# A change to a kernel

A Trainium2 kernel in Tile for eight cores. Each change is traced through the code before it is run; then its result is given, and at the end why.

## The inputs

From the reference program:

~~~python
D_MODEL = 1024
BATCH = 1
SEQ = 256
DEPTH = 2
N_META = 16
EPS = 1e-6
MASK_VALUE = -1e30
SWA_HEADS = 8
SWA_KV_HEADS = 2
SWA_HEAD_DIM = 64
SWA_WINDOW = 128
SWA_BLOCK = 128
MLA_HEADS = 8
MLA_Q_LORA = 384
MLA_KV_LORA = 256
MLA_NOPE_DIM = 64
MLA_ROPE_DIM = 32
MLA_V_DIM = 64
MLA_QUERY_BLOCK = 128
ROPE_THETA = 10000.0
ATTN_ALIGN = 128
ATTN_SPLITS = (SWA_HEADS * SWA_HEAD_DIM, SWA_KV_HEADS * SWA_HEAD_DIM, SWA_KV_HEADS * SWA_HEAD_DIM,
               MLA_Q_LORA, MLA_KV_LORA, MLA_ROPE_DIM)
ATTN_IN = sum(ATTN_SPLITS)
ATTN_MIX = SWA_HEADS * SWA_HEAD_DIM + MLA_HEADS * MLA_V_DIM
GLA_HEADS = 4
GLA_KEY_DIM = D_MODEL // 2
GLA_VALUE_DIM = D_MODEL
GLA_HEAD_K = GLA_KEY_DIM // GLA_HEADS
GLA_HEAD_V = GLA_VALUE_DIM // GLA_HEADS
GLA_GATE_RANK = 16
GLA_GATE_TAU = 16.0
GLA_CHUNK = 64
GLA_SPLITS = (GLA_KEY_DIM, GLA_KEY_DIM, GLA_VALUE_DIM, GLA_VALUE_DIM, GLA_GATE_RANK)
GLA_IN = sum(GLA_SPLITS)
PEER_N_KEYS = 128
PEER_EXPERTS = PEER_N_KEYS ** 2
~~~

The reference program's inputs, by name, type and shape, before any split over the cores:

~~~text
x: bfloat16 [1, 256, 1024]
meta_tokens: bfloat16 [16, 1024]
attn_norm: bfloat16 [1, 1024]
attn_w_in: bfloat16 [1, 1024, 1440]
mla_q_norm: bfloat16 [1, 384]
mla_w_uq: bfloat16 [1, 384, 768]
mla_kv_norm: bfloat16 [1, 256]
mla_w_ukv: bfloat16 [1, 256, 1024]
swa_sinks: bfloat16 [1, 8]
attn_w_out: bfloat16 [1, 1024, 1024]
gla_norm: bfloat16 [1, 1024]
gla_w_in: bfloat16 [1, 1024, 3088]
gla_w_gate: bfloat16 [1, 16, 512]
gla_b_gate: bfloat16 [1, 512]
gla_out_norm: bfloat16 [1, 256]
gla_w_out: bfloat16 [1, 1024, 1024]
ffn_norm: bfloat16 [2, 1024]
peer_w_query: bfloat16 [2, 1024, 1024]
peer_sub_keys: bfloat16 [2, 2, 128, 64]
peer_u: bfloat16 [2, 16384, 1024]
peer_v: bfloat16 [2, 16384, 1024]
final_norm: bfloat16 [1024]
~~~

## The kernel

This version passes the check below. Parts that the changes do not touch are left out, as marked.

~~~python
import ml_dtypes
import numpy as np
import concourse.bass as bass
from concourse import mybir
from concourse.kernels.custom_comms.mesh import tile_mesh_allgather_device, tile_mesh_alltoall_device
F32, BF, U32, I32 = mybir.dt.float32, mybir.dt.bfloat16, mybir.dt.uint32, mybir.dt.int32
KEEP = -129
ACT = mybir.ActivationFunctionType
ALU = mybir.AluOpType
AX = mybir.AxisListType
G = [list(range(8))]
EPS = 1e-6
NEG = -1e30
_ALL = ("core_a", "core_b", "hbm")
def input_shard_spec():
    return {
        "mla_w_uq": (None, None, _ALL),
        "mla_w_ukv": (None, None, _ALL),
        "swa_sinks": (None, _ALL),
        "gla_w_gate": (None, None, ("core_a", "core_b")),
        "gla_b_gate": (None, ("core_a", "core_b")),
        "gla_out_norm": (None, ("hbm",)),
        "peer_u": (None, _ALL, None),
        "peer_v": (None, _ALL, None),
    }
# ... lines 26 to 52 left out
def kernel(tc, ins, outs, dbg=None):
    nc = tc.nc
    V, S, P, GP = nc.vector, nc.scalar, nc.tensor, nc.gpsimd
# ... lines 56 to 58 left out
    def D(name, ap):
        if dbg is not None and name in dbg:
            GP.dma_start(out=dbg[name][tuple(slice(0, n) for n in ap.shape)], in_=ap)
    ET = mybir.EngineType
    with (tc.sbuf_pool(name="sb", bufs=1) as sb, tc.psum_pool(name="ps", bufs=1) as psp,
# ... lines 64 to 66 left out
        def enter(name):
            leave()
            cm = tc.tile_pool(name=name, bufs=1, reuse_waits="tile")
            stage.append(cm)
            cur[0] = cm.__enter__()
        def leave():
            if stage:
                stage.pop().__exit__(None, None, None)
                cur[0] = None
        PERS = {"tb", "gst0", "gst", "gv0", "gv", "identf", "iot", "ones", "onef", "epst", "wi", "wg_b", "wgf", "hT0", "h1", "h3",
                "p0h2", "p1h2", "p0xa", "glxa", "p1xa", "ue"}
        def t(shape, dt, name, tag=None, bufs=None):
            kw = {"tag": tag or name}
            if bufs:
                kw["bufs"] = bufs
            pool = sb if name in PERS or name.startswith(("un", "skr", "skT", "wq", "uT", "vt", "wout")) else cur[0]
            return pool.tile(shape, dt, name=name, **kw)
        def ps(shape, name, tag="mm", bufs=3, dt=F32):
            return psp.tile(shape, dt, name=name, tag=tag, bufs=bufs)
# ... lines 86 to 113 left out
        def grow(ap, n):
            nonlocal row
            GP.dma_start(out=gst[row:row + n, :], in_=ap)
            row += n
            return row - n
# ... lines 119 to 126 left out
        NG = row
# ... lines 128 to 151 left out
        def after(x, y):
            tc.add_manual_dep(x.ins, y.ins.name, mybir.DependencyInfo(mybir.DependencyClass.Sync, mybir.DependencyReason.DATA), reason="load pacing")
        class Loads:
            def __init__(self, gate, win=2):
                self.q = [gate] * win
            def go(self, out, in_):
                d = nc.sync.dma_start(out=out, in_=in_)
                g = self.q.pop(0)
                if g is not None:
                    after(d, g)
                self.q.append(d)
        def load_rows(L, dst, src, step, i0=0, i1=None):
            for i in range(i0, i1 or dst.shape[1], step):
                L.go(dst[:, i:i + step], src[i * 128:(i + step) * 128, :].rearrange("(a p) c -> p a c", p=128))
        class Tiles:
            def __init__(self, name, src):
                self.name, self.src, self.buf = name, src, {}
            def load(self, L, i0, i1):
                for i in range(i0, i1, 2):
                    b = self.buf[i // 2] = t([128, 2, 1024], BF, f"vt{self.name}{i}", tag=f"vt{i // 2}")
                    L.go(b[:], self.src[i * 128:(i + 2) * 128, :].rearrange("(a p) c -> p a c", p=128))
            def __getitem__(self, i):
                return self.buf[i // 2][:, i % 2, :]
        class Flip:
            def __init__(self, l, ne=0):
                self.ne, self.l, self.i, self.k = ne, l, 0, 0
                self.src = ins["peer_u"][l]
                self.un = Tiles(f"u{l}", self.src)
                self.uT = t([128, 16, 8, 128], BF, f"uT{l}", tag="uT")
                if ne:
                    self.ue = t([128, ne, 1024], BF, "ue")
                self.pp = {}
            def early(self, L, i0, i1):
                load_rows(L, self.ue, self.src, 2, i0, i1)
            def load(self, L, i0, i1):
                self.un.load(L, i0, i1)
            def turn(self, tag="tr", bufs=2):
                if self.i == 16:
                    return
                i = self.i
                self.i += 1
                src = self.ue[:, i] if i < self.ne else self.un[i]
                pp = self.pp[i] = ps([128, 8, 128], f"up{self.l}_{i}", tag=tag, bufs=bufs, dt=BF)
                for d in range(8):
                    P.transpose(pp[:, d, :], src[:, d * 128:(d + 1) * 128], idb)
            def take(self, eng="H"):
                if self.k == self.i:
                    return
                i = self.k
                self.k += 1
                pp = self.pp.pop(i)
                if eng == "H":
                    eng = "VA"[i % 2]
                if eng == "A":
                    S.copy(self.uT[:, i], pp[:])
                else:
                    V.tensor_copy(self.uT[:, i], pp[:])
            def step(self, n=1, eng="H"):
                for _ in range(n):
                    self.turn()
                    self.take(eng)
        def drain(g):
            for _ in g:
                pass
        bc = lambda ap, n: ap.unsqueeze(2).to_broadcast([128, ap.shape[1], n])
        r8 = lambda ap: ap.rearrange("p (r t) -> p r t", r=8)
        KT = ((0, 16), (16, 128), (144, 128))
        XS = (xm, xt0, xt1)
        warm = ps([128, 512], "warm", tag="wm", bufs=1)
        for i in range(40):
            P.matmul(warm[:, 0:128], ones[:], ones[:], start=True, stop=True)
        def fill(n):
            for _ in range(n):
                P.matmul(warm[:, 0:384], ones[:], tb[:, 0:384], start=True, stop=True)
# ... lines 226 to 249 left out
        def flip_x(j):
            c0, n = KT[j]
            pp = ps([128, 8, 128], f"xp{j}", tag="tr", bufs=2, dt=BF)
            for d in range(8):
                P.transpose(pp[:, d, 0:n], XS[j][:, d * 128:(d + 1) * 128], idb[0:n, 0:n])
            return xT[:, :, c0:c0 + n], pp[:, :, 0:n]
# ... lines 256 to 279 left out
        gvp = ps([128, 48], "gvp", dt=BF)
# ... lines 281 to 285 left out
        def whi(d):
            S.activation(wh[:, d, :], w12[:, d, :], ACT.Copy, scale=gv0[:, d:d + 1])
        def wlo(d):
            return V.scalar_tensor_tensor(wl[:, d, :], w12[:, d, :], gv0[:, d:d + 1], wh[:, d, :], ALU.mult, ALU.subtract)
# ... lines 290 to 304 left out
        lsp = ps([128, 2, 34], "lsp")
        P.matmul(lsp[:], onef[:], lsd[:], start=True, stop=True)
        kc_ = t([32, 34], F32, "krc")
        V.tensor_tensor(kc_[:], kb_[0:32, :], kb_[32:64, :], ALU.add)
# ... lines 309 to 318 left out
        x0 = flip_x(0)
        fill(8)
        V.tensor_copy(x2[0], x2[1])
        V.tensor_tensor(lsend[0:32, 5, 1, :], kc_[:], lsend[0:32, 5, 0, :], ALU.subtract)
# ... lines 323 to 328 left out
        tile_mesh_allgather_device(tc, lrx[:].rearrange("p r a b t -> p r (a b t)"), lsend[:].rearrange("p a b t -> p (a b t)"),
                                   "R p f -> S p R f", replica_groups=G)
        GP.iota(iot[:], pattern=[[1, 128], [0, 16]], base=0, channel_multiplier=0, allow_small_or_imprecise_dtypes=True)
        V.tensor_copy(*x0)
        fl0 = Flip(0)
        L0 = Loads(None, 2)
        fl0.load(L0, 0, 4)
        for d in range(3, 8):
            whi(d)
        p1 = ps([128, 272], "p1")
        for d in range(8):
# ... lines 340 to 342 left out
            if d == 3:
                fl0.step(1, "A")
            P.matmul(p1[:], wh[:, d, 0:128], xT[:, d, :], start=d == 0, stop=False)
            P.matmul(p1[:], wl[:, d, 0:128], xT[:, d, :], start=False, stop=d == 7)
        wout = t([128, 8, 1024], BF, "wout0", tag="wout")
        wsrc = ins["attn_w_out"][0].rearrange("(b h p) n -> b p h n", b=2, p=64)
        fl0.load(L0, 4, 10)
        for l in range(2):
            L0.go(sk_raw[l][:], ins["peer_sub_keys"][l].rearrange("a n k -> n a k"))
        for b in range(2):
            for c in (0, 4):
                L0.go(wout[b * 64:b * 64 + 64, c:c + 4], wsrc[b, :, c:c + 4, :])
        wq0 = t([128, 8, 1024], BF, "wq0", tag="wq")
        load_rows(L0, wq0, ins["peer_w_query"][0], 2, 0, 4)
        V.tensor_copy(uq[:, :, 96:112], uq[:, :, 80:96])
        V.tensor_copy(uq[:, :, 112:128], uq[:, :, 64:80])
        def window_values(j):
            c0, n = KT[j]
            pv = ps([128, 64], f"pv{j}", tag="acc", bufs=2)
            for d in range(8):
                P.matmul(pv[:], xT[:, d, c0:c0 + 128], wh[:, d, 128:192], start=d == 0, stop=False)
                P.matmul(pv[:], xT[:, d, c0:c0 + 128], wl[:, d, 128:192], start=False, stop=d == 7)
            (V.tensor_copy if j else S.copy)(vp[0:n, 0, j, 0:64], pv[0:n, :])
        fl0.step(1, "V")
        sinkf = t([128, 1], F32, "sinkf")
        V.tensor_copy(sinkf[:], sink[:])
        osend = t([128, 8, 2, 34], BF, "osend")
        MASK = {(0, 0): (528, 0, 16), (0, 1): (0, 0, 144), (0, 2): (144, 0, 256), (1, 0): (528, 0, 16), (1, 1): (400, 16, 128), (1, 2): (400, 144, 128)}
        QO = (1, 2, 0)
        class Head:
            def __init__(self, a, qT, kT):
                self.a, self.qT, self.kT = a, qT, kT
                self.osp = None
                self.pe, self.sm, self.sp, self.mxv = {}, {}, {}, {}
            def span(self, qi):
                return ((0, 16), (0, 144), (16, 256) if self.a == 0 else (0, 272))[qi]
            def scores(self, qi):
                q0, nq = KT[qi]
                k0, nk = self.span(qi)
                m0, mo_, mn = MASK[self.a, qi]
                sp = self.sp[qi] = ps([128, 272], f"s{qi}{self.a}")
                P.matmul(sp[0:nq, 0:nk], self.qT[:, q0:q0 + nq], self.kT[:, k0:k0 + nk], start=True, stop=False)
                P.matmul(sp[0:nq, mo_:mo_ + mn], idb[:, 0:nq], tb[:, 994 + m0:994 + m0 + mn], start=False, stop=True)
            def most(self, qi):
                nq, nk = KT[qi][1], self.span(qi)[1]
                mxv = self.mxv[qi] = t([128, 1], F32, f"mxv{qi}{self.a}")
                V.tensor_reduce(mxv[0:nq], self.sp[qi][0:nq, 0:nk], AX.X, ALU.max)
            def exps(self, qi):
                a, sp, mxv = self.a, self.sp[qi], self.mxv[qi]
                nq, nk = KT[qi][1], self.span(qi)[1]
                ngv = t([128, 1], F32, f"ngv{qi}{a}")
                if a == 0:
                    V.tensor_scalar(ngv[0:nq], mxv[0:nq], sinkf[0:nq], -1.0, ALU.max, ALU.mult)
                else:
                    V.tensor_scalar(ngv[0:nq], mxv[0:nq], -1.0, None, ALU.mult)
                sm = t([128, 2], F32, f"sm{qi}{a}")
                pe = t([128, 272], F32, f"pe{qi}{a}", tag="pe", bufs=6)
                S.activation(pe[0:nq, 0:nk], sp[0:nq, 0:nk], ACT.Exp, bias=ngv[0:nq], accum_out=sm[0:nq, 0:1])
                if a == 0:
                    S.activation(sm[0:nq, 1:2], sinkf[0:nq], ACT.Exp, bias=ngv[0:nq])
                self.pe[qi], self.sm[qi] = pe, sm
            def weights(self, qi):
# ... lines 405 to 412 left out
                if a == 0:
                    V.scalar_tensor_tensor(pe[0:nq, 0:nk], pe[0:nq, 0:nk], rs[0:nq], rx[0:nq, k0:k0 + nk], ALU.mult, ALU.mult)
                else:
                    V.tensor_scalar(pe[0:nq, 0:nk], pe[0:nq, 0:nk], rs[0:nq], None, ALU.mult)
            def flip(self, qi):
# ... lines 418 to 421 left out
                js = [j for j in range(3) if k0 <= KT[j][0] < k0 + nk]
                tp = ps([128, 3, 128], f"pt{qi}{a}", tag="tr", bufs=2)
                pt = t([128, 3, 128], F32, f"ptb{qi}{a}", tag="ptb", bufs=3)
                for j in js:
# ... lines 426 to 433 left out
            def values(self, qi, js, pt):
                if self.osp is None:
                    self.osp = ps([128, 272], f"osp{self.a}", tag="acc", bufs=2)
                q0, nq = KT[qi]
                for j in js:
                    n = KT[j][1]
                    P.matmul(self.osp[:, q0:q0 + nq], vp[0:n, self.a, j, :], pt[0:n, j, 0:nq], start=j == js[0], stop=j == js[-1])
            def out(self):
                hs = slice(self.a * 64, self.a * 64 + 64)
                orl = r8(self.osp[hs, 16:272])
                omt = r8(self.osp[hs, 0:16])
                S.copy(osend[hs, :, 0, 0:32], orl)
                S.copy(osend[hs, :, 0, 32:34], omt)
                V.tensor_tensor(osend[hs, :, 1, 0:32], orl, osend[hs, :, 0, 0:32], ALU.subtract)
                return V.tensor_tensor(osend[hs, :, 1, 32:34], omt, osend[hs, :, 0, 32:34], ALU.subtract)
        def up(w, i0, n, name):
            pp = ps([128, 272], name, tag="acc", bufs=2)
            for (c0, c1, s0, s1) in ((16, 272, 0, 32), (0, 16, 32, 34)):
                for i in range(n):
                    for a in range(2):
                        P.matmul(pp[:, c0:c1], w[:, i, :], lrx[:, :, i0 + i, a, s0:s1], start=i == 0 and a == 0, stop=i == n - 1 and a == 1)
            return pp
        rx = t([128, 272], F32, "rx")
        rxr = lrx[:, :, 6].rearrange("p r a t -> p r (a t)").bitcast(F32)
# ... lines 458 to 474 left out
        hd1 = Head(1, qbT, kbT)
        fill(2)
        hd0.scores(1)
        hd0.scores(2)
# ... lines 479 to 484 left out
        S.copy(vT[64:128, :], pk[64:128, :])
        fill(2)
        hd1.scores(1)
        hd0.most(0)
# ... lines 489 to 495 left out
        f1 = hd0.flip(1)
        fill(1)
        hd1.most(2)
        hd0.weights(2)
        fl0.step(1, "A")
        hd1.exps(2)
        hd1.scores(0)
        fill(3)
        f2 = hd0.flip(2)
        fill(2)
        hd1.most(0)
        hd0.weights(0)
        hd1.exps(0)
        f0 = hd0.flip(0)
        window_values(1)
        hd1.weights(1)
# ... lines 512 to 514 left out
        fl0.step(1, "V")
        for j, (c0, n) in enumerate(KT):
            pv = ps([128, 64], f"pvb{j}", tag="mm")
            P.transpose(pv[0:n, :], vT[64:128, c0:c0 + n], identf[64:128, 64:128])
            S.copy(vp[0:n, 1, j, 64:128], pv[0:n, :])
        g1 = hd1.flip(1)
        hd0.values(1, *f1)
        g2 = hd1.flip(2)
        hd0.values(2, *f2)
        hd0.values(0, *f0)
        hd0.out()
        g0 = hd1.flip(0)
        fill(1)
        hd1.values(1, *g1)
        hd1.values(2, *g2)
        hd1.values(0, *g0)
        sent = hd1.out()
        L2 = Loads(sent)
        load_rows(L2, wq0, ins["peer_w_query"][0], 2, 4)
        fl0.load(L2, 10, 12)
        wi = t([128, 8, 528], BF, "wi")
        wg_b = t([16, 128], BF, "wg_b")
        gwin = ins["gla_w_in"][0].rearrange("(a p) c -> p a c", p=128)
        def mid0(L):
            fl0.load(L, 12, 16)
            L.go(wi[:, :, 512:528], gwin[:, :, 3072:3088])
            L.go(wg_b[:], ins["gla_w_gate"][0])
            L.go(wi[:, :, 0:128], gwin[:, :, bass.ds(pid // 2 * 128, 128)])
        fill(3)
        orx = t([128, 8, 2, 34], BF, "orx")
        tile_mesh_alltoall_device(tc, orx[:].rearrange("p r a t -> p r (a t)"), osend[:].rearrange("p r a t -> p r (a t)"), replica_groups=G)
        skT = []
        for l in range(2):
            pp = ps([128, 128], f"skp{l}", dt=BF)
            P.transpose(pp[:], sk_raw[l][:].rearrange("p a k -> p (a k)"), idb)
            st = t([128, 256], F32, f"skT{l}")
            GP.memset(st[:], 0.0)
            S.copy(st[0:64, 0:128], pp[0:64, :])
            S.copy(st[64:128, 128:256], pp[64:128, :])
            skT.append(st)
        fl0.turn()
        fl0.turn()
        fl0.turn("mm", 3)
        fl0.take("V")
        fl0.take("A")
        fl0.take("A")
        h1 = t([128, 8, 34], F32, "h1")
        for dh in range(2):
            hp = ps([128, 4, 2, 34], f"h1p{dh}", tag="acc", bufs=2)
            for d in range(4):
                for h in range(8):
                    P.matmul(hp[:, d], wout[:, h, (dh * 4 + d) * 128:(dh * 4 + d + 1) * 128], orx[:, h], start=h == 0, stop=h == 7)
            ht = t([128, 4, 34], F32, f"h1t{dh}")
            V.tensor_tensor(ht[:], hT[:, dh * 4:dh * 4 + 4], hp[:, :, 0, :], ALU.add)
            V.tensor_tensor(h1[:, dh * 4:dh * 4 + 4], ht[:], hp[:, :, 1, :], ALU.add)
        fl0.turn()
        fl0.turn()
        fl0.turn("mm", 3)
        D("h1", h1[:])
        def norm(h, g0, name, nt, low=None, t0=0, tag=None):
            def tt(shape, dt, name_):
                return t(shape, dt, name_, tag=tag and tag + name_[len(name):])
            sq = tt([128, 8, nt], F32, name + "sq")
            S.activation(sq[:], h[:, :, t0:t0 + nt], ACT.Square)
            hg = tt([128, 8, nt], F32, name + "hg")
            V.tensor_tensor(hg[:], h[:, :, t0:t0 + nt], bc(gv[:, g0:g0 + 8], nt), ALU.mult)
            sd = tt([128, nt], F32, name + "sd")
            V.tensor_reduce(sd[:], sq[:].rearrange("p d t -> p t d"), AX.X, ALU.add)
            qh = ql = None
            if low is not None:
                qh = tt([128, 8, nt], BF, name + "qh")
                S.copy(qh[:], hg[:])
                if low:
                    ql = tt([128, 8, nt], BF, name + "ql")
                    V.tensor_tensor(ql[:], hg[:], qh[:], ALU.subtract)
            sp = ps([128, nt], name + "sp")
            P.matmul(sp[:], onef[:], sd[:], start=True, stop=True)
            ln = tt([128, nt], F32, name + "ln")
            S.activation(ln[:], sp[:], ACT.Ln, bias=epst[:], scale=1.0 / 1024)
            r = tt([128, nt], F32, name + "r")
            S.activation(r[:], ln[:], ACT.Exp, scale=-0.5)
            hi = tt([128, 8, nt], BF, name + "hi")
            norm.last = V.tensor_tensor(hi[:], hg[:], r[:].unsqueeze(1).to_broadcast([128, 8, nt]), ALU.mult)
            return qh, ql, r, hi
        def gather(hi, name, nt, xa=None):
            if xa is None:
                xa = t([128, 8, 8, nt], BF, name + "xa", tag="xa", bufs=2)[:]
            tile_mesh_allgather_device(tc, xa.rearrange("p r a t -> p r (a t)"), hi[:].rearrange("p a t -> p (a t)"), "R p f -> S p R f", replica_groups=G)
            return xa
        class Route:
            def __init__(self, l, gi, q, t0, n, R, mcol, scol):
                self.gi = gi
                self.l, self.k, self.q, self.t0, self.n, self.R, self.mcol, self.scol = l, f"p{l}g{gi}", q, t0, n, R, mcol, scol
            def tk(self, shape, dt, name, bufs=2):
                return t(shape, dt, self.k + name, tag="tk" + name, bufs=bufs)
            def first(self, s):
                R = self.R
                vals, ix, rep = self.tk([128, 2, 16], F32, "v"), self.tk([128, 3, 16], U32, "ix"), self.tk([128, 256], F32, "rep")
                sps = [s[0:R, p * 128:(p + 1) * 128] for p in range(2)]
                rps = [rep[0:R, p * 128:(p + 1) * 128] for p in range(2)]
                self.vals, self.ix = vals, ix
                for step in range(5):
                    for p in range(2):
                        sp, rp, lo, hi = sps[p], rps[p], vals[0:R, p, 0:8], vals[0:R, p, 8:16]
                        if step == 0:
                            V.max(lo, sp)
                        elif step == 1:
                            V.match_replace(rp, lo, sp, -3e38)
                        elif step == 2:
                            V.max(hi, rp)
                        elif step == 3:
                            V.max_index(ix[0:R, p, 0:8], lo, sp)
                        else:
                            V.max_index(ix[0:R, p, 8:16], hi, rp)
                        yield
                self.idr = self.tk([128, 2, 16, 16], BF, "idr")
                S.copy(self.idr[0:R], ix[0:R, 0:2, :].unsqueeze(3).to_broadcast([R, 2, 16, 16]))
            def second(self):
                R, vals, ix = self.R, self.vals, self.ix
                cand, best, rep2 = self.tk([128, 16, 16], F32, "c"), self.tk([128, 16], F32, "b"), self.tk([128, 256], F32, "rep")
                V.tensor_tensor(cand[0:R], vals[0:R, 0, :].unsqueeze(2).to_broadcast([R, 16, 16]),
# ... lines 636 to 669 left out
                yield
                with nc.allow_low_precision("one nonzero term of at most 127 in each sum"):
                    V.tensor_reduce(X[0:R], em[0:R].rearrange("p a j k -> p a k j"), AX.X, ALU.add)
                yield
# ... lines 674 to 686 left out
            def spread(self):
                R, n = self.R, self.n
                gp = ps([128, 3, 16], self.k + "gp")
                for v in range(3):
                    P.matmul(gp[:, v, 0:n], self.xe[0:R, v].rearrange("p a b -> p (a b)"), tb[0:R, self.scol:self.scol + n], start=True, stop=True)
                gs = self.tk([128, 3, 16], BF, "gs")
                V.tensor_copy(gs[:, :, 0:n], gp[:, :, 0:n])
# ... lines 694 to 702 left out
            def matrix(self):
                n = self.n
                ws = t([128, 8, 16, n], BF, self.k + "ws", tag=f"ws{n}")
                wsv = ws[:].rearrange("p s i t -> p t s i")
                for c in range(0, n, 4):
                    m = min(4, n - c)
                    wp = ps([128, 4, 128], f"{self.k}wp{c}", tag="tr", bufs=2)
                    for j in range(m):
                        P.matmul(wp[:, j, :], self.Bt[:, :, c + j], self.At[:, :, c + j], start=True, stop=True)
                    S.copy(wsv[:, c:c + m], wp[:, 0:m].rearrange("p t (s i) -> p t s i", s=8))
                    yield
                self.wr = t([128, 8, 16, n], BF, self.k + "wr", tag=f"wr{n}", bufs=2 if n == 16 else 1)
                tile_mesh_alltoall_device(tc, self.wr[:].rearrange("p s i t -> p s (i t)"), ws[:].rearrange("p s i t -> p s (i t)"), replica_groups=G)
            def room(self, rider=None):
                self.rider, self.w = rider, 8 * (self.n + (rider.n if rider else 0))
                self.wv = t([128, 16, self.w], BF, self.k + "wv")
                self.wo = self.wv[:, :, 0:8 * self.n].rearrange("p i (r t) -> p i r t", r=8)
                if rider:
                    rider.wo = self.wv[:, :, 8 * self.n:].rearrange("p i (r t) -> p i r t", r=8)
                self.ys = self.slab(f"ys{self.gi}", 8 * self.w)
            def slab(self, name, size=1152):
                return t([128, size], BF, self.k + name, tag=name)[:, 0:8 * self.w].rearrange("p (s a t) -> p s a t", s=8, a=8)
            def weigh(self, ga, c):
                n = self.n
                return V.tensor_tensor(self.wo[:, c:c + 8], ga[:, c:c + 8, :, self.t0:self.t0 + n], self.wr[:, :, c:c + 8, :].rearrange("p r i t -> p i r t"), ALU.mult)
            def down(self, vt, d0, d1, w0=0, w1=None):
                w1 = w1 or self.w
                for d in range(d0, d1, 2):
                    yp = ps([128, 2, w1 - w0], f"{self.k}yp{w0}_{d}", tag="acc", bufs=2)
                    for ih in (0, 8):
                        for e in range(2):
                            for i in range(ih, ih + 8):
                                P.matmul(yp[:, e], vt[i][:, (d + e) * 128:(d + e + 1) * 128], self.wv[:, i, w0:w1],
                                         start=e == 0 and i == 0, stop=e == 1 and i == 15, skip_group_check=True)
                        if ih:
                            a = 8 * self.n
                            if w0 < a:
                                b = min(a, w1) - w0
                                S.copy(self.ys[:, :, d:d + 2, 0:self.n].rearrange("p r d t -> p d r t"), yp[:, :, 0:b].rearrange("p d (r t) -> p d r t", r=8))
                            if w1 > a:
                                S.copy(self.ys[:, :, d:d + 2, self.n:].rearrange("p r d t -> p d r t"), yp[:, :, max(a - w0, 0):].rearrange("p d (r t) -> p d r t", r=8))
                        yield
            def send(self):
                self.yr = self.slab("yr", 1152 if self.l == 0 else 1024)
                tile_mesh_alltoall_device(tc, self.yr.rearrange("p s a t -> p s (a t)"), self.ys.rearrange("p s a t -> p s (a t)"), replica_groups=G)
            def total(self, h, h2):
                n, t0 = self.w // 8, self.t0
                sp = ps([128, 8, n], self.k + "sum")
                for rr in range(8):
                    P.matmul(sp[:], idb, self.yr[:, rr], start=rr == 0, stop=rr == 7)
                return V.tensor_tensor(h2[:, :, t0:t0 + n], h[:, :, t0:t0 + n], sp[:], ALU.add)
        def peer(l, h, nt, wq, fl, g0, late, after_v, fin=None):
            nm = f"p{l}"
            qh, ql, r, hi = norm(h, g0, nm + "n", nt, low=l == 0)
            xa = gather(hi, nm, nt)
            while fl.k < fl.i:
                fl.take()
            S.preload_act_table_set("gelu_apprx_tanh_and_others")
            parts = [qh, ql] if l == 0 else [qh]
            M0 = nt == 34
            ld = []
            if M0:
                ld.append(Loads(norm.last))
                mid0(ld[0])
            vt = Tiles(f"v{l}", ins["peer_v"][l])
            qp = ps([128, 8, nt], nm + "qp", tag="acc", bufs=2)
            for hh in range(8):
                k = 0
                for d in range(8):
                    for part in parts:
                        mm = P.matmul(qp[:, hh, :], wq[:, d, hh * 128:(hh + 1) * 128], part[:, d, :], start=k == 0, stop=k == 8 * len(parts) - 1)
                        k += 1
                if M0 and hh == 3:
                    vt.load(ld[0], 0, fl.i // 2 * 2)
            groups = [(0, 16, 128, 146, 128), (16, 16, 128, 146, 128)]
            if nt == 34:
                groups.append((32, 2, 16, 274, 144))
            rt = []
            for gi, (t0, n, R, mcol, scol) in enumerate(groups):
                q = t([128, 8, n], F32, f"{nm}q{gi}")
                V.tensor_tensor(q[:], qp[:, :, t0:t0 + n], r[:, t0:t0 + n].unsqueeze(1).to_broadcast([128, 8, n]), ALU.mult)
                rt.append(Route(l, gi, q[:].rearrange("p a b -> p (a b)"), t0, n, R, mcol, scol))
            A, B = rt[0], rt[1]
            M = rt[2] if nt == 34 else None
            fl.turn()
            sab = ps([128, 2, 256], nm + "sab", tag="acc", bufs=2)
            P.matmul(sab[:, 0, :], A.q, skT[l][:], start=True, stop=True)
            P.matmul(sab[:, 1, :], B.q, skT[l][:], start=True, stop=True)
            ga = t([128, 16, 8, nt], BF, nm + "ga")
            clock = [0.0, 1.0]
            vn = [2 * len(vt.buf)]
            def acts():
                for i in range(16):
                    ap_ = ps([128, 8, nt], f"{nm}ac{i}")
                    for d in range(8):
                        mm = P.matmul(ap_[:], fl.uT[:, i, d, :], xa[:, :, d, :], start=d == 0, stop=d == 7)
                    S.activation(ga[:, i], ap_[:], ACT.Gelu_apprx_tanh)
                    more = fl.i < 16
                    fl.step(1, "A")
                    clock[1] += 0.5 * more
                    if not ld:
                        ld.append(Loads(mm))
                    L = ld[0]
                    nv = fl.i // 2 * 2
                    if nv > vn[0]:
                        vt.load(L, vn[0], nv)
                        vn[0] = nv
                    yield
            if M:
                sm_ = ps([128, 256], nm + "sm", tag="acc", bufs=2)
                P.matmul(sm_[0:16, :], M.q, skT[l][:], start=True, stop=True)
            fl.take("A")
            fl.step(1, "A")
            act = acts()
            def run(main, *others, cost=0.25):
                live = list(others)
                for _ in main:
                    clock[0] += cost
                    for g in list(live):
                        if next(g, live) is live:
                            live.remove(g)
                        else:
                            clock[0] += cost
                    while clock[1] <= clock[0]:
# ... lines 827 to 833 left out
            if M:
                run(M.first(sm_), cost=0.02)
            run(A.spread(), cost=1.45 if M else 1.3)
            am = A.matrix()
            for _ in range(2):
# ... lines 839 to 841 left out
                clock[1] += 1.7
            drain(am)
            late[0](ld[0])
            run(B.second(), cost=0.3 if M else 0.34)
            A.room()
            B.room(M)
            late[1](A.weigh(ga, 0))
            bs = B.spread()
            next(bs)
            drain(act)
            A.weigh(ga, 8)
            drain(bs)
            av = A.down(vt, 0, 8)
            bm = B.matrix()
# ... lines 856 to 859 left out
            next(av)
            drain(bm)
            h2 = t([128, 8, nt], F32, nm + "h2")
            if M:
                drain(M.second())
                next(av)
                next(av)
                next(av)
                ms = M.spread()
                next(ms)
                drain(av)
                drain(ms)
                drain(M.matrix())
                A.send()
            else:
                drain(av)
                A.send()
            S.preload_act_table_set("natural_log_exp_and_others")
            B.weigh(ga, 0)
            B.weigh(ga, 8)
            bn = 8 * B.n
            bv = B.down(vt, 0, 4, 0, bn)
            if not M:
                next(bv)
                next(bv)
                next(bv)
                A.total(h, h2)
                f0 = fin(0, h2)
                next(f0)
                next(bv)
                next(f0)
            drain(bv)
            if M:
                M.weigh(ga, 0)
                M.weigh(ga, 8)
                drain(B.down(vt, 0, 4, bn))
            bv = B.down(vt, 4, 8)
            next(bv)
            if M:
                next(bv)
                A.total(h, h2)
                f0 = fin(0, h2)
                next(bv)
                next(f0)
            else:
                drain(f0)
            drain(bv)
            B.send()
            drain(f0)
            nf = after_v()
            if nf:
                nf.step(2)
                nf.turn()
            B.total(h, h2)
            if nf:
                nf.turn()
                fill(2)
            else:
                fill(5)
                drain(fin(1, h2))
            return h2
        wgf = t([16, 128], F32, "wgf")
        nxt = {}
        def late0(L):
            nxt["fl"] = Flip(1, 8)
            L.go(wi[:, :, 128:256], gwin[:, :, bass.ds(pid // 2 * 128 + 512, 128)])
            L.go(wi[:, :, 256:384], gwin[:, :, bass.ds(pid * 128 + 1024, 128)])
            L.go(wi[:, :, 384:512], gwin[:, :, bass.ds(pid * 128 + 2048, 128)])
        def late1(gate):
            L = Loads(gate)
            nxt["fl"].early(L, 0, 8)
            nxt["wout"] = t([128, 8, 1024], BF, "wout1", tag="wout")
            nxt["wq"] = t([128, 8, 1024], BF, "wq1", tag="wq")
            load_rows(L, nxt["wout"], ins["gla_w_out"][0], 2)
            load_rows(L, nxt["wq"], ins["peer_w_query"][1], 2)
        def after_v0():
            return nxt["fl"]
        enter("peer0")
        gxt = t([128, 2176], BF, "glxa", tag="xa", bufs=2)
        gxa = [gxt[:, 0:1024].rearrange("p (r a t) -> p r a t", r=8, a=8), gxt[:, 1024:2176].rearrange("p (r a t) -> p r a t", r=8, a=8)]
        def first_half(g, h):
            _, _, _, hi = norm(h, g_gl, "gna", 16, tag="p0n")
            yield
            yield
            gather(hi, "gla", 16, gxa[0])
        h2 = peer(0, h1, 34, wq0, fl0, g_f0, (late0, late1), after_v0, first_half)
        D("h2", h2[:])
        enter("gla")
        wout1 = nxt["wout"]
        _, _, _, hi = norm(h2, g_gl, "gn", 18, t0=16)
        gather(hi, "gl", 18, gxa[1])
        fl1 = nxt["fl"]
        fl1.take("A")
        V.tensor_copy(wgf[:], wg_b[:])
        rst = t([128, 272], F32, "rst")
        V.tensor_copy(rst[:], tb[:, 402:674])
        fl1.take("V")
        gps = {}
        for name, c0, n, tag in (("ggp", 512, 16, "mm"), ("gqp", 0, 128, "mm"), ("gkp", 128, 128, "mm"), ("gvp", 256, 128, "acc"), ("grp", 384, 128, "acc")):
            pp = ps([128, 8, 34], name, tag=tag, bufs=3 if tag == "mm" else 2)
            for d in range(8):
                P.matmul(pp[0:n, :, 0:16], wi[:, d, c0:c0 + n], gxa[0][:, :, d, :], start=d == 0, stop=False, skip_group_check=True)
            gps[name] = (pp, c0, n)
        def gproj(name):
            pp, c0, n = gps[name]
            for d in range(8):
                mm = P.matmul(pp[0:n, :, 16:34], wi[:, d, c0:c0 + n], gxa[1][:, :, d, :], start=False, stop=d == 7, skip_group_check=True)
            return pp, mm
        gp_, gmm = gproj("ggp")
        L1 = Loads(gmm)
        fl1.load(L1, 8, 16)
        g1 = t([16, 272], F32, "g1")
        V.tensor_copy(r8(g1[:, 16:272]), gp_[0:16, :, 0:32])
        S.copy(r8(g1[:, 0:16]), gp_[0:16, :, 32:34])
        qp, _ = gproj("gqp")
        zp = ps([128, 272], "gzp")
        P.matmul(zp[:], wgf[:], g1[:], start=True, stop=True)
        bg = gv[:, g_bg:g_bg + 1]
        az = t([128, 272], F32, "az")
        S.activation(az[:], zp[:], ACT.Abs, bias=bg)
        ez = t([128, 272], F32, "ez")
        S.activation(ez[:], az[:], ACT.Exp, scale=-1.0)
        lz = t([128, 272], F32, "lz")
        S.activation(lz[:], ez[:], ACT.Ln, bias=1.0)
        mz = t([128, 272], F32, "mz")
        V.tensor_scalar(mz[:], zp[:], bg, 0.0, ALU.add, ALU.min)
        fl1.turn()
        fl1.turn()
        fl1.take("V")
        fl1.take("A")
        la = t([128, 272], F32, "la")
        V.tensor_tensor(la[:], mz[:], lz[:], ALU.subtract)
        bcu = t([128, 272], F32, "bcu")
        V.tensor_tensor_scan(bcu[:], rst[:], la[:], 0.0, ALU.mult, ALU.add)
        kp, _ = gproj("gkp")
        vpp, _ = gproj("gvp")
        rp, _ = gproj("grp")
        fill(5)
        rc = t([128, 256], F32, "rc")
        V.tensor_scalar(r8(rc[:]), rp[:, :, 0:32], -80.0, None, ALU.max)
        CH = ((0, 16), (16, 64), (80, 64), (144, 64), (208, 64))
        vTb = t([128, 272], BF, "vTb")
        d2 = t([128, 272], F32, "d2")
        d1 = t([128, 272], F32, "d1")
        S.activation(d2[:], bcu[:], ACT.Exp, scale=-1.0 / 16)
        S.activation(d1[:], bcu[:], ACT.Exp, scale=1.0 / 16)
        S.copy(r8(vTb[:, 16:272]), vpp[:, :, 0:32])
        S.copy(r8(vTb[:, 0:16]), vpp[:, :, 32:34])
        er = t([128, 256], F32, "er")
        S.activation(er[:], rc[:], ACT.Exp, scale=-1.0)
        l1 = t([128, 256], F32, "l1")
        S.activation(l1[:], er[:], ACT.Ln, bias=1.0)
        kdb = t([128, 272], BF, "kdb")
        V.tensor_tensor(r8(kdb[:, 16:272]), kp[:, :, 0:32], r8(d2[:, 16:272]), ALU.mult)
        V.tensor_tensor(r8(kdb[:, 0:16]), kp[:, :, 32:34], r8(d2[:, 0:16]), ALU.mult)
        qd = t([128, 256], BF, "qd")
        V.scalar_tensor_tensor(r8(qd[:]), qp[:, :, 0:32], 128 ** -0.5, r8(d1[:, 16:272]), ALU.mult, ALU.mult)
        ktp = ps([64, 4, 128], "ktp", tag="tr", bufs=2, dt=BF)
        CT = (0, 16, 80, 144, 208)
        for n, c0 in enumerate(CT[:4]):
            P.transpose(ktp[:, n, :], kdb[:, c0:c0 + 64], idb)
        vch = t([64, 5, 128], BF, "vch")
        vtp = ps([64, 5, 128], "gvtp", tag="tr", bufs=2, dt=BF)
        for n, c0 in enumerate(CT):
            P.transpose(vtp[:, n, :], vTb[:, c0:c0 + 64], idb)
        atp = ps([64, 4, 64], "atp")
        for n in range(4):
            P.matmul(atp[:, n, :], kdb[:, 16 + n * 64:80 + n * 64], qd[:, n * 64:n * 64 + 64], start=True, stop=True)
        keT = t([64, 4, 128], BF, "keT")
        V.tensor_copy(keT[:], ktp[:])
# ... lines 1030 to 1033 left out
        V.tensor_tensor(atm[:], atp[:], tb[0:64, 674:738].unsqueeze(1).to_broadcast([64, 4, 64]), ALU.mult)
        fill(2)
        up_ = ps([128, 4, 128], "gup")
        for n, (c0, m) in enumerate(CH[:4]):
            P.matmul(up_[:, n, :], keT[0:m, n, :], vch[0:m, n, :], start=True, stop=True)
        sf = t([128, 4, 128], F32, "sf")
        sbf = t([128, 4, 128], BF, "sbf")
        for n in range(4):
            c0, m = CH[n]
            dec = d1[:, c0 + m - 1:c0 + m]
            if n == 0:
                V.tensor_copy(sf[:, 0, :], up_[:, 0, :])
# ... lines 1046 to 1049 left out
        V.scalar_tensor_tensor(r8(rg[:]), rp[:, :, 0:32], gv[:, g_on:g_on + 1], r8(sg[:]), ALU.mult, ALU.mult)
        fill(3)
        op_ = ps([128, 256], "gop", tag="tr", bufs=2)
        for n in range(4):
            P.matmul(op_[:, n * 64:n * 64 + 64], vch[:, n + 1, :], atm[:, n, :], start=n == 0, stop=False, skip_group_check=True)
        for n in range(4):
            fill(1 if n else 2)
            P.matmul(op_[:, n * 64:n * 64 + 64], sbf[:, n, :], qd[:, n * 64:n * 64 + 64], start=False, stop=n == 3, skip_group_check=True)
        osq = t([128, 256], BF, "osq")
        S.activation(osq[:], op_[:], ACT.Square)
        gsd = t([128, 8, 96], BF, "gsd")
        V.tensor_tensor(gsd[:, :, 0:32], r8(op_[:]), r8(rg[:]), ALU.mult)
        ssp = ps([128, 256], "gssp")
        P.matmul(ssp[:], ones[:], osq[:], start=True, stop=True)
        V.tensor_scalar(gsd[:, :, 32:96].bitcast(I32), r8(ssp[:].bitcast(I32)), KEEP, None, ALU.bitwise_and)
        grx = t([128, 8, 96], BF, "grx")
        tile_mesh_alltoall_device(tc, grx[:], gsd[:], replica_groups=G)
        fl1.turn()
        fl1.turn()
        fl1.take("A")
        fl1.turn()
        sb2 = t([128, 4, 32], F32, "sb2")
        sav = grx[:, :, 32:96].bitcast(F32).rearrange("p (h f) t -> p h f t", f=2)
        V.tensor_tensor(sb2[:], sav[:, :, 0, :], sav[:, :, 1, :], ALU.add)
        fl1.take("V")
        rol = t([128, 4, 32], F32, "rol")
        S.activation(rol[:], sb2[:], ACT.Ln, bias=epst[:], scale=1.0 / 256)
        ro = t([128, 4, 32], F32, "ro")
        S.activation(ro[:], rol[:], ACT.Exp, scale=-0.5)
        on = t([128, 8, 32], BF, "on")
        V.tensor_tensor(on[:].rearrange("p (h f) t -> p h f t", f=2), grx[:, :, 0:32].rearrange("p (h f) t -> p h f t", f=2),
                        ro[:].unsqueeze(2).to_broadcast([128, 4, 2, 32]), ALU.mult)
        fl1.take("V")
        fill(2)
        h3p = ps([128, 8, 32], "h3p", tag="acc", bufs=2)
        for d in range(8):
            for s in range(8):
                P.matmul(h3p[:, d, :], wout1[:, s, d * 128:(d + 1) * 128], on[:, s, :], start=s == 0, stop=s == 7)
        h3 = t([128, 8, 32], F32, "h3")
        V.tensor_tensor(h3[:], h2[:, :, 0:32], h3p[:], ALU.add)
        fl1.turn()
        fl1.turn()
        D("h3", h3[:])
        enter("peer1")
        def finish(g, h):
# ... lines 1095 to 1103 left out
            for d in range(8):
                if d == 4:
                    sp = ps([16, 1], nm + "sp", tag="tr", bufs=2)
                    P.matmul(sp[:], sd[:], onef[:, 0:1], start=True, stop=True)
                P.transpose(yp[d // 4][:, d % 4, :], hg[:, d, :], identf[:])
            ln, r = tt([16, 1], F32, "ln"), tt([16, 1], F32, "r")
            S.activation(ln[:], sp[:], ACT.Ln, bias=epst[0:16], scale=1.0 / 1024)
            S.activation(r[:], ln[:], ACT.Exp, scale=-0.5)
            yo = tt([16, 8, 128], BF, "yo")
            V.tensor_scalar(yo[:, 0:4], yp[0][:], r[:], None, ALU.mult)
            S.activation(yo[:, 4:8], yp[1][:], ACT.Copy, scale=r[:])
            yield
            yall = t([128, 8, 1024], BF, ("wout_y", "wq_y")[g], tag=("wout", "wq")[g])[0:16]
            tile_mesh_allgather_device(tc, yall, yo[:].rearrange("p a b -> p (a b)"), "R p f -> S p R f", replica_groups=G)
            nc.sync.dma_start(out=outs[0][0].rearrange("(r g p) f -> g p r f", g=2, p=16)[g], in_=yall)
        peer(1, h3, 32, nxt["wq"], fl1, g_f1, (lambda L: None,) * 2, lambda: None, finish)
        leave()
~~~

## The check

Each version is built for the chip and then run in the instruction-level simulator with its race detector on. The run must end, and the outputs must be finite and agree with the reference within bounds. A version can fail by a data race, a semaphore race, a deadlock, NaN or inf, wrong values, a read of memory that it has not written, or a refusal by the build. The simulator fills memory that was never written with NaN and refuses most reads of bytes that still belong to an earlier tile. Tile gives a tile its slot at its first write; tiles of one tag take their slots in the order in which the code first writes them, while other ready work may be reordered; a deadlock over slots is found when the kernel is built.

## Change 1, to the kernel above

~~~diff
--- before.py
+++ after.py
@@ -587,7 +587,7 @@
                 if low:
                     ql = tt([128, 8, nt], BF, name + "ql")
                     V.tensor_tensor(ql[:], hg[:], qh[:], ALU.subtract)
-            sp = ps([128, nt], name + "sp")
+            sp = ps([128, nt], name + "sp", tag="tr", bufs=2)
             P.matmul(sp[:], onef[:], sd[:], start=True, stop=True)
             ln = tt([128, nt], F32, name + "ln")
             S.activation(ln[:], sp[:], ACT.Ln, bias=epst[:], scale=1.0 / 1024)
@@ -747,7 +747,7 @@
                 tile_mesh_alltoall_device(tc, self.yr.rearrange("p s a t -> p s (a t)"), self.ys.rearrange("p s a t -> p s (a t)"), replica_groups=G)
             def total(self, h, h2):
                 n, t0 = self.w // 8, self.t0
-                sp = ps([128, 8, n], self.k + "sum")
+                sp = ps([128, 8, n], self.k + "sum", tag="tr", bufs=2)
                 for rr in range(8):
                     P.matmul(sp[:], idb, self.yr[:, rr], start=rr == 0, stop=rr == 7)
                 return V.tensor_tensor(h2[:, :, t0:t0 + n], h[:, :, t0:t0 + n], sp[:], ALU.add)
@@ -904,16 +904,15 @@
             else:
                 drain(f0)
             drain(bv)
+            drain(f0)
             B.send()
-            drain(f0)
             nf = after_v()
             if nf:
                 nf.step(2)
-                nf.turn()
+                half(3)
             B.total(h, h2)
             if nf:
-                nf.turn()
-                fill(2)
+                half(2)
             else:
                 fill(5)
                 drain(fin(1, h2))
@@ -931,7 +930,6 @@
             nxt["wout"] = t([128, 8, 1024], BF, "wout1", tag="wout")
             nxt["wq"] = t([128, 8, 1024], BF, "wq1", tag="wq")
             load_rows(L, nxt["wout"], ins["gla_w_out"][0], 2)
-            load_rows(L, nxt["wq"], ins["peer_w_query"][1], 2)
         def after_v0():
             return nxt["fl"]
         enter("peer0")
@@ -942,6 +940,15 @@
             yield
             yield
             gather(hi, "gla", 16, gxa[0])
+        gps = {}
+        GP5 = [("ggp", 512, 16, "mm"), ("gqp", 0, 128, "mm"), ("gkp", 128, 128, "mm"), ("gvp", 256, 128, "acc"), ("grp", 384, 128, "acc")]
+        def half(k):
+            for _ in range(k):
+                name, c0, n, tag = GP5.pop(0)
+                pp = ps([128, 8, 34], name, tag=tag, bufs=3 if tag == "mm" else 2)
+                for d in range(8):
+                    P.matmul(pp[0:n, :, 0:16], wi[:, d, c0:c0 + n], gxa[0][:, :, d, :], start=d == 0, stop=False, skip_group_check=True)
+                gps[name] = (pp, c0, n)
         h2 = peer(0, h1, 34, wq0, fl0, g_f0, (late0, late1), after_v0, first_half)
         D("h2", h2[:])
         enter("gla")
@@ -949,17 +956,14 @@
         _, _, _, hi = norm(h2, g_gl, "gn", 18, t0=16)
         gather(hi, "gl", 18, gxa[1])
         fl1 = nxt["fl"]
+        fl1.turn()
+        fl1.turn()
+        fl1.take("V")
         fl1.take("A")
         V.tensor_copy(wgf[:], wg_b[:])
         rst = t([128, 272], F32, "rst")
         V.tensor_copy(rst[:], tb[:, 402:674])
-        fl1.take("V")
-        gps = {}
-        for name, c0, n, tag in (("ggp", 512, 16, "mm"), ("gqp", 0, 128, "mm"), ("gkp", 128, 128, "mm"), ("gvp", 256, 128, "acc"), ("grp", 384, 128, "acc")):
-            pp = ps([128, 8, 34], name, tag=tag, bufs=3 if tag == "mm" else 2)
-            for d in range(8):
-                P.matmul(pp[0:n, :, 0:16], wi[:, d, c0:c0 + n], gxa[0][:, :, d, :], start=d == 0, stop=False, skip_group_check=True)
-            gps[name] = (pp, c0, n)
+        fl1.turn()
         def gproj(name):
             pp, c0, n = gps[name]
             for d in range(8):
@@ -967,12 +971,15 @@
             return pp, mm
         gp_, gmm = gproj("ggp")
         L1 = Loads(gmm)
-        fl1.load(L1, 8, 16)
+        fl1.load(L1, 8, 12)
+        load_rows(L1, nxt["wq"], ins["peer_w_query"][1], 2)
+        fl1.load(L1, 12, 16)
         g1 = t([16, 272], F32, "g1")
         V.tensor_copy(r8(g1[:, 16:272]), gp_[0:16, :, 0:32])
         S.copy(r8(g1[:, 0:16]), gp_[0:16, :, 32:34])
         qp, _ = gproj("gqp")
-        zp = ps([128, 272], "gzp")
+        fl1.take("V")
+        zp = ps([128, 272], "gzp", tag="tr", bufs=2)
         P.matmul(zp[:], wgf[:], g1[:], start=True, stop=True)
         bg = gv[:, g_bg:g_bg + 1]
         az = t([128, 272], F32, "az")
~~~

### Trace

1. The diff, hunk by hunk.
   - `norm`: `sp` moves from tag "mm" (3 banks) to "tr" (2 banks).
   - `total`: `sp` moves likewise.
   - `peer` tail: `drain(f0)` goes before `B.send()`; one `nf.turn()` becomes `half(3)`; the second one plus `fill(2)` becomes `half(2)`.
   - `late1`: the load of `nxt["wq"]` goes; the `t(...)` call stays.
   - `gps`, `GP5`, `half` are defined before the first `peer(...)` call.
   - GLA head: two turns, two takes and a third turn; the projection loop goes.
   - After `gproj("ggp")`: loads of u rows 8–12, then wq, then u rows 12–16. One take is added, and `zp` moves to "tr".

2. PSUM total. The printed tags are "mm" 3, "tr" 2, "acc" 2 and "wm" 1, eight banks together. No bufs value changes. The moved tiles are [128,34], [128,8,18] and [128,272] F32, at most 1088 bytes, so each fits a 2 KiB bank. The bank count stays at eight.

3. Does `norm` in peer 0 find a "tr" slot? Before it stand `fl0.turn()`, `fl0.turn()`, `fl0.turn("mm", 3)`, with no take after them. Both "tr" slots therefore hold transposes, and `P.matmul(sp[:], onef[:], sd[:], ...)` needs a third. The readers are in `while fl.k < fl.i: fl.take()`, after `gather` in the code. A cycle would need a take to depend on `sp`. A take reads `pp` and writes `self.uT[:, i]`; neither comes from norm. The takes run on the vector and scalar engines, and the blocked instruction is on the tensor engine. The rule stated for slots orders only first writes within one tag; other ready work may move ahead. So the two copies can be scheduled while `sp` waits, and the slot is released. On the scalar engine `ACT.Ln` is not ready until `sp` is written, so it need not be queued in front of the copy. No cycle follows, though the order in the code is the reverse of the order needed. A gather treated as a barrier to later tracing would change this; nothing printed says that it is one.

4. The same question at peer 1. The flip counters of `fl1` run as follows: `nf.step(2)` gives i=2, k=2; two turns i=4; takes V and A k=4; a turn i=5; `take("V")` before `zp` k=5; two turns i=7; takes k=7. After the all-to-all: two turns i=9, take k=8, turn i=10, takes k=9 and k=10. The last two turns give i=12, k=10. So two "tr" tiles are again pending when `norm(h3)` asks for one. The takes write `uT` rows 10 and 11, which norm does not touch, and the argument of step 3 applies.

5. The tightest "tr" sequence inside GLA. It is pp0, pp1 (taken in `step(2)`), `sum`, the `gn` sp, pp2, pp3, pp4, `gzp`, pp5, pp6, `ktp`, `gvtp`. pp2 needs `sum` read, done by the add in `total`. pp4 needs pp2 read, done by `fl1.take("V")` before it. `gzp` needs pp3 read, done by `fl1.take("A")`. pp5 needs pp4 read, and its take precedes `zp`. pp6 needs `gzp` read: `az` and `mz` are both traced before those turns. `ktp` and `gvtp` follow the takes of pp5 and pp6. After the all-to-all, turns 7 and 8 are pending, `take("A")` frees 7, and turn 9 takes that slot. This holds in code order.

6. "mm" while `half` holds it. `half(3)` writes ggp, gqp and gkp, all three slots, inside peer 0. `B.total` and the `gn` norm would have been a fourth and fifth tile; both are now "tr", and `gzp` too. The next "mm" tile is `atp`, after the two readers of ggp that make `g1`. `gup` follows the readers of gqp and gkp (`qd`, `kdb`). The first-half `norm` also uses "tr", after `A.total` and after A, B and M `matrix` have finished with "tr".

7. "acc". `half(2)` writes gvp and grp once `drain(bv)` has traced every `down` copy. `grp` is read last for `rg`, `gvp` for `vTb`. The next printed "acc" tile is `h3p`, after all of those. Clear.

8. Do the split projections accumulate properly? `half` writes columns 0:16 with `start=d == 0`, and `gproj` writes 16:34 with `start=False`. The Trainium skill's PSUM page says the first matmul clears the bits of its bank and quadrants, and that a later one without that flag overwrites where the bit is clear. Columns 16:34 are thus overwritten at d=0 and accumulated after. Each of the five tiles has its own bank, and the work traced in between goes to other banks. The sums are as before.

9. New names and their inputs. `peer` calls `half` as a closure; it is bound before `peer(0, ...)`. In peer 1 `after_v` returns None, so it is not called and `GP5`, popped 3+2=5, is not overrun. `half` reads `wi`: 0:128 and 512:528 come from `mid0`, the rest from `late0`, all traced earlier. It reads `gxa[0]`, written by the gather in `first_half`; `drain(f0)` now comes before `half(3)`, so write precedes read.

10. Collective order. The "gla" gather now precedes `B.send()` on every core alike. Its source `hi` comes from `norm` at `next(f0)`, and its destination is separate from `ys`, `yr`. In peer 1 f0 was already drained in the `else` branch, so the second drain is empty. No operand is shared.

11. The wq load. `nxt["wq"]` lives in the persistent pool by its "wq" prefix, tag "wq". Its first write is now in GLA, after wq0's last read in peer 0's `qp`; its first read is peer 1's `qp`, traced later. `Loads(gmm)` now queues 2 + 4 + 2 DMAs, each behind the one two before it. The u tiles use tags vt4..vt7, whose former v tiles were read by `down` in peer 0. No wait points forward.

12. Rows turned against rows loaded. Turns 0–7 read `ue`, filled by `early(L, 0, 8)`. Turn 8 is the first after `grx`, and turns 8–11 read rows 8–12, the first load. Rows 12–15 are read in peer 1. All are written first.

13. Act pacing in peer 1. At the first `acts` step i is 14 where it used to be 13, so `more` is true twice, not three times. `clock[1]` grows by 0.5 less, so activations are traced no later and `A.weigh(ga, 0)` does not lose its inputs on that account. The body of the loop advancing `act` is left out, as are `_tables` and part of `finish`; the latter begins after `A.total` has given back its bank.

14. Weighing. No race, unwritten read or illegal operand appears: every moved PSUM tile is still written by the tensor engine and read by vector or scalar. The riskiest new access is the norm matmul into "tr" while two pending transposes hold both slots (steps 3 and 4); what closes it is that `fl.take()` depends on nothing from norm and may be scheduled first. The remaining risk is a build-time slot deadlock there. The forecast is a pass.

Verdict before the run: it passes the check (chance of passing: 77 in 100).

### Result

The version deadlocked.

~~~text
concourse.bass_interp.DeadlockException: Deadlock detected!
Tile p0nsp_958 (needed by I-959, InstMatmult from kernel.py::591) is waiting for a slot of tag 'tr' of pool 'ps' (bufs=2); all of that tag's slots are held by up0_7_915, up0_8_924.
If the tiles on a line above must be live at the same time, raise bufs= for their tag or give some of them another tag.
Core 0, ins I-961, InstActivation from kernel.py::593 deadlocked waiting for instruction I-959, InstMatmult from kernel.py::591 to complete in instruction I-961
Core 0, ins I-963, InstActivation from kernel.py::595 deadlocked waiting for instruction I-961, InstActivation from kernel.py::593 to complete in instruction I-963
Core 0, ins I-965, InstTensorTensor from kernel.py::597 deadlocked waiting for instruction I-963, InstActivation from kernel.py::595 to complete in instruction I-965
Core 0, ins I-971, InstRemoteDMABroadcastHostgenTriggerAnt from custom_comms/mesh.py::144 deadlocked waiting for instruction I-965, InstTensorTensor from kernel.py::597 to complete in instruction I-971
Core 0, ins I-972, InstRemoteWaitInc from custom_comms/mesh.py::156 deadlocked waiting for instruction I-971, InstRemoteDMABroadcastHostgenTriggerAnt from custom_comms/mesh.py::144 to complete in instruction I-972
Core 0, ins I-973, InstTensorCopy from kernel.py::206 deadlocked waiting for instruction I-963, InstActivation from kernel.py::595 to start in instruction I-973
Core 0, ins I-974, InstTensorCopy from kernel.py::208 deadlocked waiting for instruction I-965, InstTensorTensor from kernel.py::597 to start in instruction I-974
Core 0, ins I-975, InstTensorCopy from kernel.py::206 deadlocked waiting for instruction I-973, InstTensorCopy from kernel.py::206 to start in instruction I-975
Core 0, ins I-976, InstLoadActFuncSet from kernel.py::760 deadlocked waiting for instruction I-975, InstTensorCopy from kernel.py::206 to start in instruction I-976
Core 0, ins I-978, InstDMACopy from kernels/tile_own_df978ff0
~~~

## Trying a fix

`p0nsp` (I-959) waits for tag `tr`, whose two slots `up0_7` and `up0_8` hold. Before `norm`, two turns on `tr` and one on `mm` are untaken; their takes follow `gather`. Step 3 of the trace let those copies overtake, but the message has the scalar copy I-973 wait for the Exp I-963 to start, and the vector copy I-974 for I-965; both hang on I-959. The change set this off by moving `sp` in `norm` to `tr`. The tail of the message is cut. A repair must give peer norms a free slot: `mm`, as before. Only `gn`, traced while `half` fills `mm`, needs `tr`; it and `gna` pass no `low`, peer norms do. Taking early would instead put copies ahead of the norm. This also mends `norm(h3)`, entered with flips 10 and 11 untaken.

~~~diff
--- before.py
+++ after.py
@@ -588,5 +588,6 @@
                     ql = tt([128, 8, nt], BF, name + "ql")
                     V.tensor_tensor(ql[:], hg[:], qh[:], ALU.subtract)
-            sp = ps([128, nt], name + "sp", tag="tr", bufs=2)
+            ptag, pbufs = ("tr", 2) if low is None else ("mm", 3)
+            sp = ps([128, nt], name + "sp", tag=ptag, bufs=pbufs)
             P.matmul(sp[:], onef[:], sd[:], start=True, stop=True)
             ln = tt([128, nt], F32, name + "ln")
~~~

Both peer norms return to the `mm` bank that served them before the change, so the untaken flips no longer block them. `gna` and `gn` stay on `tr`, where every earlier tile has its reader traced first. Banks stay at eight. The new risk is a fault that the first deadlock hid: the earlier `gla` gather, the later wq load, or the use of `tr` in `finish`. Recounting the printed slots shows no second cycle, so a pass is likelier. Chance of passing: 80 in 100.

The patched version passed the check.

The check passed, so giving the peer norms "mm" removes the cycle; the patch cures the fault. It was not run on a chip. It gives up the "tr" slot for those two norms and keeps the rest of the change. That `norm(h3)` would have blocked was not shown by a run of its own. "Only `gn`" holds among the norms: `p0g1sum` also comes while `half` holds "mm", and it stays in "tr".

## Why change 1 failed

The deciding rule comes from the message: each take's copy was kept behind the norm's work on its own engine. That other ready work may be reordered did not mean that it was. Before the change `sp` was "mm", and of those three slots the untaken turns held only one, so the norm never depended on a copy traced after it.

On a chip. The build stops while the instructions are being ordered, so no program exists and nothing reaches a chip.

The trace in hindsight. Step 3 found the right place and closed it wrongly: "it need not be queued in front of the copy". It took permission to reorder for a guarantee that the takes would move ahead, while itself noting that "the order in the code is the reverse of the order needed". That note, with the takes on the very engines that run the norm's later work, was enough to withhold the closure.

Step 4 leaned on the same argument. Its count is right, so peer 1 would likely block too (not run); the patched version has `p1nsp` back on "mm".

Step 12 miscounts: seven rows (0 to 6) are turned before `grx`, so the first turn after it is row 7, from `ue`, as step 5's own list implies. The conclusion there stands. Step 14 inherits step 3's error.

To carry over. When a tile moves to another PSUM tag, list the tiles of that tag still unread at its first write; if they fill its slots, see that every reader of at least one of them is traced before it, and do not count on the scheduler to lift them over its dependents on the same engines.
